# A change to a kernel

A Trainium2 kernel in raw Bass. Each change is traced through the code before it is run; then its result is given, and at the end why.

## The inputs

From the reference program:

~~~python
D_MODEL = 1024
BATCH = 1
SEQ = 256
DEPTH = 1
GRID_W = 64
ATT_HEADS = 8
ATT_KV_HEADS = 2
ATT_HEAD_DIM = 64
ATT_WIDTH = ATT_HEADS * ATT_HEAD_DIM
ATT_KV_WIDTH = ATT_KV_HEADS * ATT_HEAD_DIM
Q_BLOCK = 128
ROPE_THETA = 10000.0
HG_HEADS = 4
HG_DK = 128
HG_DV = 128
HG_WIDTH_K = HG_HEADS * HG_DK
HG_WIDTH_V = HG_HEADS * HG_DV
HG_CHUNK = 64
N_BRANCH = 2
IN_SPLITS = (ATT_WIDTH, ATT_KV_WIDTH, ATT_KV_WIDTH,
             HG_WIDTH_K, HG_WIDTH_K, HG_WIDTH_K, HG_WIDTH_V, HG_WIDTH_V,
             N_BRANCH * D_MODEL)
IN_WIDTH = sum(IN_SPLITS)
PEER_HEADS = 8
PEER_NKEYS = 128
PEER_N_EXPERTS = PEER_NKEYS * PEER_NKEYS
PEER_DKEY = 256
PEER_TOPK = 16
PEER_TOKEN_BLOCK = 128
PLE_DIM = 256
EPS = 1e-6
ATTN_WIDTH = D_MODEL // 2
ATTN_HEAD_DIM = 64
N_ATTN_HEADS = ATTN_WIDTH // ATTN_HEAD_DIM
MLSTM_WIDTH = D_MODEL - ATTN_WIDTH
N_MLSTM_HEADS = 4
MLSTM_HEAD_DIM = MLSTM_WIDTH // N_MLSTM_HEADS
MLSTM_CHUNK = 64
CONV_WIDTH = 4
ATTN_BLOCK = 128
N_MOD = 6
def setup_inputs(seed=0):
    out = dict(first_inputs(seed))
    for name, value in second_inputs(seed + 1).items():
        if name != "x":
            out[name + "_2"] = value
    return out
def setup_inputs(seed=0):
    import zlib
    import numpy as np
    out = dict(_drawn_inputs(seed))
    spreads = {}
    factors = {'norm_mix': 2.936,
     'q_norm': 8.0,
     'k_norm': 8.0,
     'hg_lb_raw': 5.286,
     'hg_out_norm': 3.672,
     'norm_ple': 66.32,
     'g_mix_2': 4.669,
     'b_conv_2': 31.896,
     'b_igate_2': 64.0,
     'q_norm_g_2': 8.0,
     'k_norm_g_2': 8.0,
     'mlstm_norm_g_2': 30.745,
     'g_ffn_2': 12.958,
     'norm_ffn': 3.111}
    for name, (base, spread) in spreads.items():
        noise = np.random.default_rng([zlib.crc32(name.encode()), seed]).standard_normal(out[name].shape)
        drawn = base * np.exp(spread * noise) if base else spread * noise
        out[name] = __import__('jax').numpy.asarray(drawn.astype(out[name].dtype))
    for name, factor in factors.items():
        out[name] = (out[name] * factor).astype(out[name].dtype)
    return out
~~~

## The kernel

This version passes the check below. Parts that the changes do not touch are left out, as marked.

~~~python
from contextlib import ExitStack
import numpy as np
import concourse.bass as bass
from concourse import mybir
F32 = mybir.dt.float32
U32 = mybir.dt.uint32
U8 = mybir.dt.uint8
ALU = mybir.AluOpType
ACT = mybir.ActivationFunctionType
AX = mybir.AxisListType.X
P = 128
S = 256
NB = S // P
D = 1024
KD = D // P
EPS = 1e-6
HD = 64
AH, AKV = 8, 2
GH = 4
LEVELS = 8
PH = 8
TOPK = 16
NKEYS = 128
SLOTS = PH * TOPK
HALF = 8
U_RING, V_RING, DIAG_RING = 8, 8, 8
FF = 2816
FC = FF // P
NEG = -3.0e38
W_SLOTS = 3
TILE = KD * 512
ADA_PARTS = (0, 1, 2, 3, 6, 7, 8, 9, 4, 5, 10, 11)
LATE = 9
EARLY = 6
ADA_AT = {0: 3, 2: 4, 4: 5}
PLE_SCALE, PLE_TURN, PLE_GATE, PLE_ADD = PH + 2, PH + 4, PH + 6, PH + 7
SEARCH_END = 6
GELU_C = 0.7978845608028654
C_ROPE = 0
C_LOGC = C_ROPE + NB * 64
C_TRI = C_LOGC + NB * S
C_IOTA = C_TRI + S
C_IDENT = C_IOTA + TOPK
C_SEL = C_IDENT + P
C_ONE = C_SEL + GH * P
C_END = C_ONE + 1
L_LB = 0
L_CONV = 16
L_CONVB = 48
L_C = 56
L_IF = 64
L_MIX, L_PLE = 66, 74
L_ADA = 82
L_GAIN2 = 114
L_EPS = 130
L_END = 131
def tile_list():
    ada = [(f"ada{i}", KD, 512, "w_ada", 0, 512 * ADA_PARTS[i]) for i in range(12)]
    t, at = [ada[0]], 0
    for n, w in (("q", 512), ("kv", 256), ("hq", 512), ("hf", 512), ("hb", 512), ("hi", 512), ("hg", 512),
                 ("g0", 512), ("g1", 512), ("g2", 512), ("g3", 512)):
        t.append(("in_" + n, KD, w, "w_in", 0, at))
        at += w
    t += ada[1:EARLY]
    t += [("up_att", 4, D, "w_up_att", 0, 0), ("up_hg", 4, D, "w_up_hg", 0, 0)]
    t += [(f"out{i}", KD, 512, "w_out", 0, 512 * i) for i in range(2)]
    t += [(f"peer_q{i}", KD, 512, "peer_wq", 0, 512 * i) for i in range(4)]
    t += [("peer_q0b", KD, 512, "peer_wq", 0, 0), ("ple_proj", 2, D, "ple_proj", 0, 0)]
    t += ada[EARLY:]
    t += [(f"ple{i}", KD, 512, "ple_gate", 0, 512 * i) for i in range(2)]
    t += [("in2_" + n, KD, 512, "w_in_2", 0, 512 * i) for i, n in enumerate(("q", "k", "v", "qm", "km"))]
# ... lines 72 to 77 left out
    t += [(f"down{i}", min(4, FC - 4 * i), D, "w_down", 512 * i, 0) for i in range(6)]
    return t
TILES = tile_list()
TILE_NO = {t[0]: n for n, t in enumerate(TILES)}
def ada_products(i):
    return [(f"ada{i}",)] + ([("ada_col", i - 1)] if i not in (0, 1, EARLY) and i <= 8 else [])
def product_list():
    def turned(n):
        return [(n, b, h) for b in range(NB) for h in range(2)]
    def half(n, b):
        return [(n, b, h) for h in range(2)]
    def rows(n):
        return [(n, b) for b in range(NB)]
    def cols(n, halves=2):
        return [(n, h) for h in range(halves)]
    p = [("ada0",)] + turned("n1T") + [("ada_col", 0)]
    p += rows("in_q") + rows("in_kv") + cols("in_hq") + cols("in_hf") + cols("in_hb")
# ... lines 95 to 103 left out
    for n, lv in enumerate(reversed(range(LEVELS))):
        for i in range(made, ADA_AT.get(n, made)):
            p += ada_products(i)
        made = ADA_AT.get(n, made)
        p += [("g_A", lv, b, d) for d in range(2) for b in (range(NB) if lv < LEVELS - 1 else [0])]
    p += [("g_O", 0), ("g_O", 1)] + ada_products(EARLY - 1)
    p += [("g_OT", 0), ("g_OT", 1), ("ada_col", EARLY - 1)]
    p += [(n, b, h) for b in range(NB) for h in range(2) for n in ("up_att", "up_hg")]
    p += turned("mT") + rows("out0") + rows("out1")
    p += half("n2T", 0) + [("peer_q0", 0), ("peer_q1", 0), ("keys", 0, 0), ("peer_q2", 0), ("keys", 0, 1)]
    p += half("n2T", 1) + [("peer_q3", 0), ("keys", 0, 2), ("keys", 0, 3)]
    p += [("peer_q1", 1), ("peer_q2", 1), ("keys", 1, 1), ("peer_q3", 1), ("keys", 1, 2), ("peer_q0b", 1)]
    p += [("keys", 1, 3), ("keys", 1, 0)]
    p += [("ple_proj", b, h) for b in range(NB) for h in range(2)]
    for i in range(EARLY, 12):
        p += ada_products(i)
    p += half("experts", 0) + half("n3T", 0) + [("ple0", 0), ("ple1", 0)] + half("experts", 1)
    p += half("n4T", 0) + [("in2_q", 0)] + half("n3T", 1) + [("ple0", 1), ("ple1", 1), ("in2_k", 0)]
    p += half("n4T", 1) + [("in2_q", 1), ("in2_k", 1)] + rows("in2_v") + cols("in2_qm") + cols("in2_km")
    p += [("d_qT", b) for b in range(NB)] + [("d_kT", b) for b in range(NB)] + [("in2_if",)] + rows("in2_vm")
    p += [("d_S", b, i, g) for b in range(NB) for i in range(2) for g in range(2)] + rows("in2_og")
    p += [("m_cols",), ("m_M", 0), ("m_M", 1)] + [("m_S", h) for h in range(GH)]
    p += [("d_PT", 0, 0, q) for q in range(2)] + [("d_Y", 0)]
    p += [("d_PT", 1, sb, q) for sb in range(NB) for q in range(2)]
    for b in range(NB):
        p += [("m_num", b), ("m_den", b)]
    p += [("d_Y", 1)]
    p += half("catT", 0) + [("out2_0", 0)] + half("catT", 1) + [("out2_0", 1)] + rows("out2_1") + turned("n5T")
    for i in range(6):
        for n in (f"gate{i}", f"up{i}"):
            p += cols(n, 2 if i < 5 else 1)
    p += [("down", b, h) for b in range(NB) for h in range(2)]
    return p
PLAN = {name: n for n, name in enumerate(product_list())}
def two_blocks(nc, a, out):
    with ExitStack() as ctx:
        def sb(name, cols, dt=F32):
            return ctx.enter_context(nc.sbuf_tensor(name, [P, cols], dt))
        def sem(name):
            return ctx.enter_context(nc.semaphore(name))
        x_t = sb("x_t", NB * D)
        big = sb("big", 30720)
        rows2 = sb("rows2", 2 * D)
        const = sb("const", C_END)
        lmask = sb("lmask", LEVELS * 2 * P, U8)
        gqk = sb("gqk", 10 * HD)
# ... lines 150 to 160 left out
        wring = sb("wring", W_SLOTS * TILE)
        c_rep_t = sb("c_rep", KD * P)
        ps = ctx.enter_context(nc.psum_tensor("ps", [P, 8, 512], F32))
        def at(t, lo, n):
            return t[:, lo:lo + n]
        x = x_t[:, :].rearrange("p (b d) -> p b d", b=NB)
        c_rep = c_rep_t[:, :].rearrange("p (c n) -> p c n", c=KD)
        hT = at(big, 0, KD * S).rearrange("p (c t) -> p c t", c=KD)
        gts = at(big, 2048, 4096).rearrange("p (b n) -> p b n", b=NB)
# ... lines 170 to 176 left out
        AT = at(big, 14848, 2048).rearrange("p (s h t) -> p s h t", s=NB, h=GH)
# ... lines 178 to 181 left out
        R = 20480
# ... lines 183 to 190 left out
        E = [at(big, R, 2048), rows2[:, :]]
        qd = [at(big, R + 2048 + 4096 * i, 2048).rearrange("p (d n) -> p d n", d=2) for i in range(2)]
        kd = [at(big, R + 4096 + 4096 * i, 2048).rearrange("p (d n) -> p d n", d=2) for i in range(2)]
        o_t = at(big, R, 1024).rearrange("p (b n) -> p b n", b=NB)
        o_sq = at(big, R + 1024, 512)
        merged = at(big, R + 2048, 2048).rearrange("p (b n) -> p b n", b=NB)
        tmp = at(big, R + 4096, 512)
        h2T = [at(big, lo, D).rearrange("p (c t) -> p c t", c=KD) for lo in (0, 26624)]
        pqT = [at(big, lo, 2048).rearrange("p (n t) -> p n t", n=16) for lo in (2048, 20480)]
        sc = [at(big, lo, 2048).rearrange("p (n k) -> p n k", n=16) for lo in (6144, 16384)]
        cand = at(big, 18432, 2048).rearrange("p (h i j) -> p h i j", h=PH, i=TOPK)
        hot = at(big, 18432, 2048)
        mod = at(big, 20480, 2 * D).rearrange("p (j d) -> p j d", j=2)
        ada_rows = [at(big, 512 * (i % 4) if 0 < i < EARLY else 22528 + 512 * (i % 2), 512) for i in range(8)]
        subkeys = at(big, 12288, 2 * PH * NKEYS)
        top_v = at(big, 23552, 256).rearrange("p (n k) -> p n k", n=16)
        top_i = at(big, 23808, 256).bitcast(U32).rearrange("p (n k) -> p n k", n=16)
        top_f = at(big, 24064, 256).rearrange("p (h s k) -> p h s k", h=PH, s=2)
        best_v = at(big, 24320, 128).rearrange("p (h k) -> p h k", h=PH)
        best_i = at(big, 24448, 128).bitcast(U32).rearrange("p (h k) -> p h k", h=PH)
        pos_u = at(big, 24576, 256).bitcast(U32).rearrange("p (s n) -> p s n", s=2)
        pos_f = at(big, 24832, 256).rearrange("p (s n) -> p s n", s=2)
        part = at(big, 25088, 256).rearrange("p (s n) -> p s n", s=2)
        two_in = at(big, 25344, 512)
        cut = at(rows2, D, 512)
        two_v = at(big, 25856, 2 * TOPK).rearrange("p (n k) -> p n k", n=2)
# ... lines 217 to 237 left out
        DT1 = at(big, 17408, 512).rearrange("p (h t) -> p h t", h=GH)
        gl = at(big, 17920, 2560).rearrange("p (r t) -> p r t", r=10)
        cat = at(big, 26624, 2048).rearrange("p (b n) -> p b n", b=NB)
        hm_sq = at(big, 17920, 512)
        gT = at(big, 2048, FC * S).rearrange("p (c t) -> p c t", c=FC)
        ff_e = at(big, 7680, 512)
        tmp2 = at(big, 19456, 1024)
        h3T = at(big, 16384, KD * S).rearrange("p (c t) -> p c t", c=KD)
        ident = at(const, C_IDENT, P)
        iota = at(const, C_IOTA, TOPK)
        tri = at(const, C_TRI, S)
        one = at(const, C_ONE, 1)
        eps = at(lane, L_EPS, 1)
        lbs = at(small, 0, 24)
        lb, one_lb = at(small, 24, 8), at(small, 32, 8)
        mx1, sum1 = at(small, 40, 16), at(small, 56, 16)
        g_max, g_sum = at(small, 72, 8), at(small, 80, 8)
        mx2, sum2 = at(small, 88, 16), at(small, 104, 16)
        mcols, emt, den = at(small, 120, 16), at(small, 136, 8), at(small, 144, 8)
        a_dot = at(small, 152, HALF)
        ge = [at(small, 160 + 8 * i, HALF) for i in range(4)]
        w_now = at(small, 192, 2 * HALF)
        c_e, c_s = at(small, 208, 8), at(small, 216, 8)
        modc = at(small, 224, 4 * KD)
        product_done = sem("product_done")
# ... lines 263 to 294 left out
        def bank(name, n=512, lo=0):
            return ps[:, PLAN[name] % 8, lo:lo + n]
        def wait_product(eng, *name):
            eng.wait_ge(product_done, PLAN[name] + 1)
        def wait_moved(eng, *name):
            eng.wait_ge(bank_emptied[PLAN[name] % 8], PLAN[name] // 8 + 1)
        def emptied(*name):
            return bank_emptied[PLAN[name] % 8]
        STATS = [(n, b) for n in ("norm0", "a", "g", "norm1") for b in range(NB)]
        STATS += [("norm2", 0), ("norm3", 0), ("norm2", 1), ("norm3", 1)]
        STATS += [(n, b) for n in ("da", "m", "norm4") for b in range(NB)]
        STAT = [{"a": 10, "g": 4, "da": 16, "m": 4}.get(n, 1) for n, _ in STATS]
        STAT_AT = [sum(STAT[:i]) for i in range(len(STAT))]
        A_STAT, G_STAT, DA_STAT, M_STAT = (STATS.index((n, 0)) for n in ("a", "g", "da", "m"))
        GROUPED = [n for n, w in enumerate(STAT) if w > 1]
        def norm_stat(k, b):
            return STATS.index((f"norm{k}", b))
        def stat(t, n):
            return t[:, STAT_AT[n]:STAT_AT[n] + STAT[n]]
        block = ctx.enter_context(nc.Block())
        @block.sync
        def _(sp):
            sp.dma_start(lane[:, :], a["lane"]).then_inc(lane_landed, 16)
            sp.dma_start(x, a["x"].rearrange("(b p) d -> p b d", p=P)).then_inc(x_landed, 16)
            for n, (name, k, w, src, r0, c0) in enumerate(TILES):
# ... lines 320 to 332 left out
                if n == 0:
                    sp.dma_start(const[:, :], a["const"]).then_inc(const_landed, 16)
                    sp.dma_start(gqk[:, 0:512].rearrange("p (h n) -> p h n", h=AH),
                                 a["q_norm"].partition_broadcast(P).unsqueeze(1).to_broadcast([P, AH, HD]))\
# ... lines 337 to 349 left out
        def _(pe):
            made = [0]
            def reserved(*name):
                n = PLAN[name]
                pe.wait_ge(bank_emptied[n % 8], n // 8)
                return ps[:, n % 8, :]
            def begin(*name):
                n = PLAN[name]
                assert n == made[0], (name, n, made[0])
                made[0] += 1
                if n >= 8:
                    pe.wait_ge(bank_emptied[n % 8], n // 8)
                return ps[:, n % 8, :]
            def tile(name, k, w):
                n = TILE_NO[name]
                pe.wait_ge(tile_landed[n % W_SLOTS], 16 * (n // W_SLOTS + 1))
                slot = n % W_SLOTS * TILE
                return wring[:, slot:slot + k * w].rearrange("p (c n) -> p c n", c=k)
            def turn(name, src, blocks=range(NB)):
                for b in blocks:
                    for h in range(2):
                        o = begin(name, b, h)
                        for c in range(4):
                            last = nc.tensor.transpose(o[:, c * P:(c + 1) * P],
                                                       src[:, b, (4 * h + c) * P:(4 * h + c + 1) * P], ident)
                        last.then_inc(product_done, 1)
            def by_rows(name, lhs, k=KD, w=512, wide=512, blocks=range(NB)):
                wt = tile(name, k, wide)
                for b in blocks:
                    for c0 in range(0, wide, w):
                        o = begin(*((name, b) if wide == w else (name, b, c0 // w)))
                        for c in range(k):
                            last = nc.tensor.matmul(o[:, 0:w], lhs[:, c, b * P:(b + 1) * P], wt[:, c, c0:c0 + w],
                                                    start=(c == 0), stop=(c == k - 1))
                        last.then_inc(product_done, 1)
            def by_cols(name, w=512):
                wt = tile(name, KD, w)
                for h in range(w // 256):
                    o = begin(name, h)
                    for c2 in range(2):
                        for c in range(KD):
                            n0 = (2 * h + c2) * P
                            last = nc.tensor.matmul(o[:, c2 * S:(c2 + 1) * S], wt[:, c, n0:n0 + P], hT[:, c, :],
                                                    start=(c == 0), stop=(c == KD - 1))
                    last.then_inc(product_done, 1)
            def wait_turned(name, blocks=range(NB)):
                for b in blocks:
                    for h in range(2):
                        wait_moved(pe, name, b, h)
            def ada_part(i):
                wt = tile(f"ada{i}", KD, 512)
                o = begin(f"ada{i}")
                for c in range(KD):
                    last = nc.tensor.matmul(o, c_rep[:, c, :], wt[:, c, :], start=(c == 0), stop=(c == KD - 1))
                last.then_inc(product_done, 1)
                if i not in (0, 1, EARLY) and i <= 8:
                    ada_col(i - 1)
            def ada_col(i):
                wait_moved(pe, f"ada{i}")
                o = begin("ada_col", i)
                for n in range(4):
                    last = nc.tensor.matmul(o[:, n:n + 1], ada_rows[i][:, n * P:(n + 1) * P], ident[:, 0:1],
                                            start=True, stop=True)
                last.then_inc(product_done, 1)
            pe.wait_ge(c_ready, 1)
            ada_part(0)
            pe.wait_ge(const_landed, 16)
            pe.wait_ge(h_ready, 2)
            turn("n1T", h_t)
            ada_col(0)
            wait_turned("n1T")
            by_rows("in_q", hT)
            by_rows("in_kv", hT, w=256, wide=256)
            for n in ("in_hq", "in_hf", "in_hb"):
                by_cols(n)
            for n in ("in_hi", "in_hg", "in_g0", "in_g1", "in_g2", "in_g3"):
                by_rows(n, hT)
            pe.wait_ge(a_rot, 2)
            for b in range(NB):
                o = begin("a_qT", b)
                for j in range(4):
                    last = nc.tensor.transpose(o[:, j * P:(j + 1) * P], qn[:, b, j * P:(j + 1) * P], ident)
                last.then_inc(product_done, 1)
            o = begin("a_kT")
            for b in range(NB):
                last = nc.tensor.transpose(o[:, b * P:(b + 1) * P], qn[:, b, 512:640], ident)
            last.then_inc(product_done, 1)
            wait_moved(pe, "a_qT", 0)
            wait_moved(pe, "a_qT", 1)
            wait_moved(pe, "a_kT")
            for b in range(NB):
                for i in range(2):
                    for g in range(AKV):
                        o = begin("a_S", b, i, g)
                        r = slice(g * HD, (g + 1) * HD)
                        for j in range(2):
                            last = nc.tensor.matmul(o[:, j * S:(j + 1) * S], a_qT[r, 2 * i + j, b * P:(b + 1) * P],
                                                    a_kT[r, :], start=True, stop=True)
                        last.then_inc(product_done, 1)
            for b in range(NB):
                pe.wait_ge(a_probs, 8 * b + 8)
                for s_b in range(NB):
                    for q in range(2):
                        o = begin("a_PT", b, s_b, q)
                        for i in range(4):
                            last = nc.tensor.transpose(o[:, i * P:(i + 1) * P],
                                                       a_P[:, b, 4 * q + i, s_b * P:(s_b + 1) * P], ident)
                        last.then_inc(product_done, 1)
                for s_b in range(NB):
# ... lines 459 to 516 left out
            for b in range(NB):
                for h in range(2):
                    for name, lhs, wt in (("up_att", yT, wa), ("up_hg", oT, wh)):
                        o = begin(name, b, h)
                        for c in range(4):
                            last = nc.tensor.matmul(o, lhs[:, c, b * P:(b + 1) * P], wt[:, c, h * 512:(h + 1) * 512],
                                                    start=(c == 0), stop=(c == 3))
                        last.then_inc(product_done, 1)
# ... lines 525 to 529 left out
            def turn_query(b):
                pe.wait_ge(h_ready, 3 + b)
                turn("n2T", h_t, [b])
            def query(name, b):
                wt = tile(name, KD, 512)
                o = begin(name, b)
                for n in range(4):
                    for c in range(KD):
                        last = nc.tensor.matmul(o[:, n * P:(n + 1) * P], wt[:, c, n * P:(n + 1) * P], h2T[b][:, c, :],
                                                start=(c == 0), stop=(c == KD - 1))
                last.then_inc(product_done, 1)
            def score(b, q):
                wait_moved(pe, "peer_q0b" if b and q == 0 else f"peer_q{q}", b)
                o = begin("keys", b, q)
                for i in range(4):
                    n = 4 * q + i
                    last = nc.tensor.matmul(o[:, i * P:(i + 1) * P], pqT[b][:, n, :], subkeys[:, n * P:(n + 1) * P],
                                            start=True, stop=True)
                last.then_inc(product_done, 1)
            turn_query(0)
# ... lines 550 to 562 left out
            query("peer_q2", 1)
            score(1, 1)
            query("peer_q3", 1)
            score(1, 2)
            query("peer_q0b", 1)
            score(1, 3)
            score(1, 0)
            pe.sem_inc(v_free, V_RING)
            pe.wait_ge(pT_landed, 16)
            by_rows("ple_proj", pT, k=2, w=512, wide=D)
            for i in range(EARLY, LATE):
                ada_part(i)
            def experts(head, banks, closing=False):
                for j in range(TOPK):
                    pe.wait_ge(diag_built, head * TOPK + j + 1)
                    pe.wait_ge(v_landed[j % V_RING], (head * (TOPK // V_RING) + j // V_RING + 1) * 16)
                    for h in range(2):
                        last = nc.tensor.matmul(banks[h], diag[:, j % DIAG_RING, :],
                                                v_ring[:, j % V_RING, h * 512:(h + 1) * 512],
                                                start=False, stop=(closing and j == TOPK - 1), skip_group_check=True)
                    last.then_inc(v_free, 1)
            def residual(b, banks):
                for h in range(2):
                    nc.tensor.matmul(banks[h], ident, x[:, b, h * 512:(h + 1) * 512], start=True, stop=False,
                                     skip_group_check=True)
            banks = [reserved("experts", 0, h) for h in range(2)]
            residual(0, banks)
            for i in range(LATE, 12):
                with pe.Fori(0 if i == LATE else i - LATE + 1, i - LATE + 2) as head:
                    experts(head, banks)
                ada_part(i)
            with pe.Fori(12 - LATE + 1, PH - 1) as head:
                experts(head, banks)
            experts(PH - 1, banks, closing=True)
            for h in range(2):
                begin("experts", 0, h)
            pe.wait_ge(v_free, SLOTS + V_RING)
            pe.sem_inc(product_done, 2)
            banks = [reserved("experts", 1, h) for h in range(2)]
            residual(1, banks)
            with pe.Fori(PH, PLE_SCALE) as head:
                experts(head, banks)
            pe.wait_ge(h_ready, 5)
            turn("n3T", h_t, [0])
            with pe.Fori(PLE_SCALE, PLE_TURN) as head:
                experts(head, banks)
# ... lines 609 to 611 left out
            with pe.Fori(PLE_TURN, 2 * PH - 1) as head:
                experts(head, banks)
            experts(2 * PH - 1, banks, closing=True)
            for h in range(2):
                begin("experts", 1, h)
# ... lines 617 to 637 left out
            for name, lo in (("d_qT", 0), ("d_kT", 512)):
                for b in range(NB):
                    o = begin(name, b)
                    for j in range(4):
                        last = nc.tensor.transpose(o[:, j * P:(j + 1) * P], qk2[:, b, lo + j * P:lo + (j + 1) * P],
                                                   ident)
                    last.then_inc(product_done, 1)
            wt = tile("in2_if", KD, 8)
            o = begin("in2_if")
            for g in range(2):
# ... lines 648 to 686 left out
            def probs_turned(b):
                pe.wait_ge(d_probs, 8 * b + 8)
                P2 = (d_P0, d_P1)[b]
                for s_b in range(b + 1):
                    for q in range(2):
                        o = begin("d_PT", b, s_b, q)
                        for i in range(4):
                            last = nc.tensor.transpose(o[:, i * P:(i + 1) * P],
                                                       P2[:, 4 * q + i, s_b * P:(s_b + 1) * P], ident)
                        last.then_inc(product_done, 1)
            def attended(b):
                for s_b in range(b + 1):
                    for q in range(2):
                        wait_moved(pe, "d_PT", b, s_b, q)
                o = begin("d_Y", b)
                for h in range(AH):
                    for s_b in range(b + 1):
                        last = nc.tensor.matmul(o[:, h * HD:(h + 1) * HD], d_PT[:, s_b, h, :],
                                                va[:, s_b, h * HD:(h + 1) * HD], start=(s_b == 0), stop=(s_b == b))
                last.then_inc(product_done, 1)
# ... lines 707 to 711 left out
                def pair(s_b, h):
                    return DT0[:, h, b * P:(b + 1) * P] if s_b == 0 else DT1[:, h, :]
# ... lines 714 to 751 left out
            for i in range(6):
                k = TILES[TILE_NO[f"down{i}"]][1]
                wt = tile(f"down{i}", k, D)
                pe.wait_ge(ff_ready, min(2 * i + 2, FC // 2))
                for n, o in enumerate(outs):
                    b, h = n // 2, n % 2
                    for c in range(k):
                        f = 4 * i + c
                        last = nc.tensor.matmul(o, gT[:, f, b * P:(b + 1) * P], wt[:, c, h * 512:(h + 1) * 512],
                                                start=(f == 0), stop=(f == FC - 1))
                    if i == 5:
# ... lines 763 to 766 left out
        def _(act):
            steps = [0]
            def link(ins):
                steps[0] += 1
                ins.then_inc(act_step, 1)
                act.wait_ge(act_step, steps[0])
            def rsqrt(n):
                act.wait_ge(ms_ready, GROUPED.index(n) + 1)
                link(nc.scalar.activation(stat(lnms, n), stat(ms, n), ACT.Ln))
                nc.scalar.activation(stat(rstd, n), stat(lnms, n), ACT.Exp, scale=-0.5).then_inc(rstd_ready, 1)
            def rms(k, b):
                n = norm_stat(k, b)
                link(nc.scalar.activation(h_t[:, b, :], x[:, b, :], ACT.Square, accum_out=stat(ms, n)))
                link(nc.scalar.activation(stat(lnms, n), stat(ms, n), ACT.Ln, bias=eps, scale=1.0 / D))
                nc.scalar.activation(stat(rstd, n), stat(lnms, n), ACT.Exp, scale=-0.5).then_inc(rstd_ready, 1)
            def move(dst, *name, n=512, src=None):
                wait_product(act, *name)
                nc.scalar.activation(dst, bank(name, n) if src is None else src, ACT.Copy).then_inc(emptied(*name), 1)
            def move_turned(name):
                for b in range(NB):
                    for h in range(2):
                        o = PLAN[(name, b, h)] % 8
                        move(hT[:, 4 * h:4 * h + 4, b * P:(b + 1) * P], name, b, h,
                             src=ps[:, o, :].rearrange("p (c t) -> p c t", c=4))
            def ada_moves(i):
                if i < 8:
                    move(ada_rows[i], f"ada{i}")
                else:
                    move(mod[:, (i - 8) // 2, (i % 2) * 512:(i % 2 + 1) * 512], f"ada{i}")
                if i not in (0, 1, EARLY) and i <= 8:
                    move(modc[:, 4 * i - 4:4 * i], "ada_col", i - 1, n=4)
            act.wait_ge(lane_landed, 16)
            nc.scalar.activation(c_e, lane[:, L_C:L_C + KD], ACT.Tanh, scale=0.5).then_inc(c_exp, 1)
            act.wait_ge(lb_sub, 1)
            nc.scalar.activation(lbs[:, 0:16], lbs[:, 0:16], ACT.Exp).then_inc(lb_exp, 1)
            act.wait_ge(x_landed, 16)
            for b in range(NB):
                rms(0, b)
            move(ada_rows[0], "ada0")
            move(modc[:, 0:4], "ada_col", 0, n=4)
            rsqrt(A_STAT)
            rsqrt(A_STAT + 1)
# ... lines 809 to 817 left out
            for b in range(NB):
                move(hi[:, b, :], "in_hi", b)
            for b in range(NB):
                wait_product(act, "in_hg", b)
# ... lines 822 to 831 left out
            for b in range(NB):
                o = PLAN[("a_qT", b)] % 8
                move(a_qT[:, :, b * P:(b + 1) * P], "a_qT", b, src=ps[:, o, :].rearrange("p (c t) -> p c t", c=4))
            move(a_kT, "a_kT", n=S)
            act.wait_ge(mask_packed, 1)
            for b in range(NB):
# ... lines 838 to 860 left out
            for b in range(NB):
                rsqrt(G_STAT + b)
            ada_moves(EARLY - 1)
            for b in range(NB):
                o = PLAN[("g_OT", b)] % 8
                move(oT[:, :, b * P:(b + 1) * P], "g_OT", b, src=ps[:, o, :].rearrange("p (c t) -> p c t", c=4))
            move(modc[:, 4 * EARLY - 4:4 * EARLY], "ada_col", EARLY - 1, n=4)
            move_turned("mT")
            def query_turned(b):
                for h in range(2):
                    o = PLAN[("n2T", b, h)] % 8
                    move(h2T[b][:, 4 * h:4 * h + 4, :], "n2T", b, h, src=ps[:, o, :].rearrange("p (c t) -> p c t", c=4))
            def query_out(name, b):
                q = int(name[6])
                o = PLAN[(name, b)] % 8
                move(pqT[b][:, 4 * q:4 * q + 4, :], name, b, src=ps[:, o, :].rearrange("p (c t) -> p c t", c=4))
            def scores_out(b, q):
                o = PLAN[("keys", b, q)] % 8
                move(sc[b][:, 4 * q:4 * q + 4, :], "keys", b, q, src=ps[:, o, :].rearrange("p (c t) -> p c t", c=4))
            act.wait_ge(x_whole, 1)
            rms(1, 0)
# ... lines 882 to 898 left out
            query_out("peer_q0b", 1)
            scores_out(1, 3)
            scores_out(1, 0)
            def best(b):
                act.wait_ge(best_ready, b + 1)
                nc.scalar.activation(best_v, best_v, ACT.Exp).then_inc(best_exp, 1)
            for b in range(NB):
                for h in range(2):
                    move(pp[:, b, h * 512:(h + 1) * 512], "ple_proj", b, h)
            best(0)
            for i in range(EARLY, LATE):
                ada_moves(i)
            def spread(head):
                for half in range(2):
                    act.wait_ge(gelu_in, 2 * head + half + 1)
                    nc.scalar.activation(ge[1], ge[0], ACT.Tanh, scale=GELU_C).then_inc(gelu_exp, 1)
                    act.wait_ge(w_ready, 2 * head + half + 1)
                    for j in range(HALF):
                        act.wait_ge(v_free, head * TOPK + half * HALF + j + 1 + V_RING - DIAG_RING)
                        nc.scalar.activation(diag[:, j, :], ident, ACT.Copy,
                                             scale=w_now[:, half * HALF + j:half * HALF + j + 1])\
                          .then_inc(diag_built, 1)
            with act.Fori(0, SEARCH_END) as head:
                spread(head)
            best(1)
            for i in range(LATE, 12):
                ada_moves(i)
            with act.Fori(SEARCH_END, PH) as head:
                spread(head)
            def whole(b):
                for h in range(2):
                    move(x[:, b, h * 512:(h + 1) * 512], "experts", b, h)
                for h in range(2):
                    wait_moved(act, "experts", b, h)
                rms(2, b)
            def ple_tanh(b):
                for i in range(2):
                    wait_product(act, f"ple{i}", b)
                    if b:
                        act.wait_ge(ple_done, i + 1)
                    nc.scalar.activation(tmp2[:, i * 512:(i + 1) * 512], bank((f"ple{i}", b)), ACT.Tanh, scale=0.5)\
                      .then_inc(ple_exp, 1)
# ... lines 941 to 956 left out
            for b in range(NB):
                move(va[:, b, :], "in2_v", b)
            for c in range(2):
                act.wait_ge(conv_done, c + 1)
                nc.scalar.activation(silu_e[:, 4 * c:4 * c + 4, :], qkm[:, 4 * c:4 * c + 4, :], ACT.Tanh, scale=0.5)\
                  .then_inc(conv_exp, 1)
            for name, dst in (("d_qT", d_qT), ("d_kT", d_kT)):
                for b in range(NB):
                    o = PLAN[(name, b)] % 8
                    move(dst[:, :, b * P:(b + 1) * P], name, b, src=ps[:, o, :].rearrange("p (c t) -> p c t", c=4))
            act.wait_ge(m_abs, 1)
            link(nc.scalar.activation(gl[0:GH, 2, :], gl[0:GH, 2, :], ACT.Exp))
            nc.scalar.activation(gl[0:GH, 2, :], gl[0:GH, 2, :], ACT.Ln, bias=1.0).then_inc(m_log, 1)
            for b in range(NB):
                move(vm[:, b, :], "in2_vm", b)
            for b in range(NB):
                P2 = (d_P0, d_P1)[b]
# ... lines 974 to 1008 left out
        def _(pool):
            steps = [0]
            def link(ins):
                steps[0] += 1
                ins.then_inc(pool_step, 1)
                pool.wait_ge(pool_step, steps[0])
            pool.wait_ge(mask_landed, 16)
            nc.gpsimd.tensor_copy(lmask[:, :], lmask_f).then_inc(mask_packed, 1)
            pool.wait_ge(g_scanned, 1)
            nc.gpsimd.tensor_tensor(ksum, kk[:, 0, :], kk[:, 1, :], ALU.add).then_inc(g_ks, 1)
            nc.gpsimd.memset(at(big, 14848, 2048), 0.0).then_inc(g_zeroed, 1)
            wait_product(pool, "a_YT", 1)
            for i in range(2):
                nc.gpsimd.memset(at(big, R + 2048 + 4096 * i, 4096), 0.0).then_inc(g_zeroed, 1)
            wait_moved(pool, "g_O", 0)
            pool.dma_start(gain, a["norm_ffn"].partition_broadcast(P)).then_inc(gain_landed, 16)
            wait_product(pool, "mT", 0, 0)
            pool.dma_start(pT, a["pT"].rearrange("(c p) t -> p c t", p=P)).then_inc(pT_landed, 16)
            pool.wait_ge(indexed, 1)
            wait_product(pool, "keys", 0, 3)
            def copy_idx(g):
                where = g[1] * HALF
                nc.gpsimd.tensor_copy(idx_now[:, g[1] % 4 * HALF:(g[1] % 4 + 1) * HALF],
                                      idx_t[:, bass.ds(g[0] * HALF + where, HALF)]).then_inc(idx_copied, 1)
                pool.wait_ge(idx_copied, g[0] + g[1] + 1)
            def gather(ring, table, j, g, free, landed):
                pool.wait_ge(free, (g[0] + g[1]) * HALF + j + 1)
                pool.sem_inc(slot_granted, 1)
                where = g[1] % 4 * HALF + j
                pool.indirect_dma_start(ring[:, j, :], None, table,
                                        bass.IndirectOffsetOnAxis(idx_now[:, where:where + 1], 0))\
                    .then_inc(landed[j], 16)
            def fetch(first, n, last=False):
                if not last:
                    copy_idx((first, n + 1))
                for j in range(HALF):
                    if not last:
                        gather(u_ring, a["peer_u"], j, (first, n + 1), u_free, u_landed)
                    gather(v_ring, a["peer_v"], j, (first, n), v_free, v_landed)
            copy_idx((0, 0))
            for j in range(HALF):
                gather(u_ring, a["peer_u"], j, (0, 0), u_free, u_landed)
            wait_product(pool, "keys", 1, 0)
            with pool.Fori(0, PH // 2 - 1) as pair:
                for n in range(4):
                    fetch(pair * 4, n)
            for i in range(8):
                wait_moved(pool, "ada_col", i)
            for i in range(8, 12):
                wait_moved(pool, f"ada{i}")
            link(nc.gpsimd.tensor_tensor(modc, modc, lane[:, L_ADA:L_ADA + 4 * KD], ALU.add))
            for j in range(2):
                scale = modc[:, (2 * j + 1) * KD:(2 * j + 2) * KD]
                link(nc.gpsimd.tensor_scalar(scale, scale, 1.0, None, ALU.add))
                link(nc.gpsimd.tensor_tensor(scale, scale, lane[:, L_GAIN2 + j * KD:L_GAIN2 + (j + 1) * KD], ALU.mult))
            pool.sem_inc(modc_ready, 1)
            pool.wait_ge(indexed, NB)
            with pool.Fori(PH // 2 - 1, PH - 1) as pair:
                for n in range(4):
                    fetch(pair * 4, n)
            for n in range(4):
                fetch(4 * (PH - 1), n, last=(n == 3))
            wait_product(pool, "experts", NB - 1, 1)
            for j in range(2):
                pool.dma_start(scratch_row, a["b_ada"][(3 * j + 2) * D:(3 * j + 3) * D].partition_broadcast(P))\
                    .then_inc(row_landed, 16)
                pool.wait_ge(row_landed, 16 * (j + 1))
                last = nc.gpsimd.tensor_tensor(mod[:, j, :], mod[:, j, :], scratch_row, ALU.add)
                if j == 0:
                    link(last)
            last.then_inc(mod_ready, 1)
        @block.vector
        def _(dve):
            steps = [0]
            def link(ins):
                steps[0] += 1
                ins.then_inc(dve_step, 1)
                dve.wait_ge(dve_step, steps[0])
# ... lines 1087 to 1089 left out
            def mean(n, width):
                ts(stat(ms, n), stat(ms, n), 1.0 / width, EPS, ALU.mult, ALU.add).then_inc(ms_ready, 1)
            def group_squares(n, src, sq, groups, width):
                link(tt(sq, src, src, ALU.mult))
                link(nc.vector.tensor_reduce(stat(ms, n), sq.rearrange("p (g n) -> p g n", g=groups), AX, ALU.add))
                mean(n, width)
            def scale(k, b, gain_row=None):
                dve.wait_ge(rstd_ready, norm_stat(k, b) + 1)
                r = stat(rstd, norm_stat(k, b))
                if gain_row is None:
                    ts(h_t[:, b, :], x[:, b, :], r, None, ALU.mult).then_inc(h_ready, 1)
                else:
                    stt(h_t[:, b, :], x[:, b, :], r, gain_row, ALU.mult, ALU.mult).then_inc(h_ready, 1)
            def turned(name, b, to, gain_cols, shift_cols=None):
                for h in range(2):
                    wait_product(dve, name, b, h)
                    dst = to[:, 4 * h:4 * h + 4, b * P:(b + 1) * P]
                    last = tt(dst, heads(bank((name, b, h)), 4),
                              gain_cols[:, 4 * h:4 * h + 4].unsqueeze(2).to_broadcast([P, 4, P]), ALU.mult)
                    if shift_cols is not None:
                        link(last)
                        last = tt(dst, dst, shift_cols[:, 4 * h:4 * h + 4].unsqueeze(2).to_broadcast([P, 4, P]),
                                  ALU.add)
                    last.then_inc(emptied(name, b, h), 1)
            def heads(t, n):
                return t.rearrange("p (h n) -> p h n", h=n)
            def sigmoid(t):
                link(ts(t, t, 1.0, None, ALU.add))
                link(nc.vector.reciprocal(t, t))
# ... lines 1119 to 1121 left out
            link(tt(c_s, c_e, lane[:, L_C:L_C + KD], ALU.mult))
            nc.vector.tensor_copy(c_rep, c_s.unsqueeze(2).to_broadcast([P, KD, P])).then_inc(c_ready, 1)
            r0, r1 = lane[:, L_LB:L_LB + 8], lane[:, L_LB + 8:L_LB + 16]
            link(tt(lbs[:, 16:24], r0, r1, ALU.max))
# ... lines 1126 to 1221 left out
            def masked(mask, dst, *name):
                wait_product(dve, *name)
                nc.vector.copy_predicated(dst, mask.unsqueeze(1).to_broadcast([P, GH, P]), heads(bank(name), GH))\
                  .then_inc(emptied(*name), 1)
            def level_mask(lv, d):
                return lmask[:, (2 * lv + d) * P:(2 * lv + d + 1) * P]
            def differences(n):
                m = 1 << (LEVELS - 1 - n)
                p4 = Pc.rearrange("p d (g s m) -> p (d g) s m", s=2, m=m)
                e4 = E[n % 2].rearrange("p (g s m) -> p g s m", s=2, m=m)
                ref = p4[:, :, 0, m - 1:m].to_broadcast([P, 2 * GH * S // (2 * m), m])
                tt(e4[:, :, 0, :], ref, p4[:, :, 0, :], ALU.subtract)
                tt(e4[:, :, 1, :], p4[:, :, 1, :], ref, ALU.subtract).then_inc(g_diff, 1)
# ... lines 1235 to 1318 left out
            def top16(values, indices, src, spare):
                link(nc.vector.max(values[:, 0:8], src))
                link(nc.vector.match_replace(spare, values[:, 0:8], src, NEG))
                nc.vector.max_index(indices[:, 0:8], values[:, 0:8], src)
                link(nc.vector.max(values[:, 8:16], spare))
                return nc.vector.max_index(indices[:, 8:16], values[:, 8:16], spare)
            def candidates():
                nc.vector.tensor_copy(top_f.rearrange("p h s k -> p (h s k)"), top_i.rearrange("p n k -> p (n k)"))
                v4 = top_v.rearrange("p (h s) k -> p h s k", s=2)
                link(tt(cand, v4[:, :, 0, :].unsqueeze(3).to_broadcast([P, PH, TOPK, TOPK]),
                        v4[:, :, 1, :].unsqueeze(2).to_broadcast([P, PH, TOPK, TOPK]), ALU.add))
# ... lines 1330 to 1374 left out
                def chain(ins, k):
                    ins.then_inc(gelu_step, 1)
                    dve.wait_ge(gelu_step, g * 4 + k)
# ... lines 1378 to 1388 left out
                def chain(ins, k):
                    ins.then_inc(search_step, 1)
                    dve.wait_ge(search_step, piece * 6 + k)
                    dve.sem_inc(search_go, 1)
# ... lines 1393 to 1423 left out
            def ple_add(b):
                for i in range(2):
                    n = (f"ple{i}", b)
                    c = slice(i * 512, (i + 1) * 512)
                    t = tmp2[:, i * 512:(i + 1) * 512]
                    dve.wait_ge(ple_exp, 2 * b + i + 1)
                    dve.sem_inc(emptied(*n), 1)
                    link(stt(t, t, 1.0, pp[:, b, c], ALU.add, ALU.mult))
                    stt(x[:, b, c], t, 0.5, x[:, b, c], ALU.mult, ALU.add).then_inc(ple_done, 1)
                dve.wait_ge(ple_done, 2 * b + 2)
                dve.sem_inc(x_whole, 1)
# ... lines 1435 to 1452 left out
            def qk_out(n, b):
                i = ("in2_q", "in2_k").index(n)
                wait_product(dve, n, b)
                nc.vector.tensor_copy(qk2[:, b, i * 512:(i + 1) * 512], bank((n, b))).then_inc(emptied(n, b), 1)
# ... lines 1457 to 1542 left out
            def attention_out(b):
                s8 = sum2[:, 8 * b:8 * b + 8]
                dve.wait_ge(d_probs, 8 * b + 8)
                link(nc.vector.reciprocal(s8, s8))
                wait_product(dve, "d_Y", b)
                tt(heads(cat[:, b, 0:512], AH), heads(bank(("d_Y", b)), AH), s8.unsqueeze(2).to_broadcast([P, AH, HD]),
                   ALU.mult).then_inc(cat_ready, 1)
                dve.wait_ge(cat_ready, 2 * b + 1)
                dve.sem_inc(emptied("d_Y", b), 1)
# ... lines 1552 to 1565 left out
            def mlstm_out(b):
                hm = cat[:, b, 512:1024]
                dve.wait_ge(rstd_ready, M_STAT + b + 1)
                link(tt(heads(hm, GH), heads(hm, GH), stat(rstd, M_STAT + b).unsqueeze(2).to_broadcast([P, GH, P]),
                        ALU.mult))
                link(stt(hm, hm, 0.5, g_m[:, :], ALU.mult, ALU.mult))
                wait_moved(dve, "in2_og", b)
                stt(hm, ogs[:, b, :], 1.0, hm, ALU.add, ALU.mult).then_inc(cat_ready, 1)
# ... lines 1574 to 1583 left out
            def gated_add(src, gate_row, b, c, t, factor):
                link(stt(t, src, factor, gate_row[:, c], ALU.mult, ALU.mult))
                return tt(x[:, b, c], x[:, b, c], t, ALU.add)
# ... lines 1587 to 1615 left out
            for b in range(NB):
                for h in range(2):
                    wait_product(dve, "down", b, h)
                    if b == 1 and h == 0:
                        dve.wait_ge(x_ready, 1)
                    last = gated_add(bank(("down", b, h)), mod[:, 1, :], b, slice(h * 512, (h + 1) * 512),
                                     tmp2[:, h * 512:(h + 1) * 512], 0.5)
                last.then_inc(x_ready, 1)
def kernel(**inputs):
# ... lines 1625 to 1651 left out
        np.full((P, 1), EPS, np.float32)], axis=1)
    pos = np.arange(S)
    inv = 10000.0 ** (-np.arange(16, dtype=np.float32) / 16)
    ang = np.stack([(pos // 64)[:, None] * inv, (pos % 64)[:, None] * inv], axis=1).astype(np.float32)
    const = np.zeros((P, C_END), np.float32)
    rope = np.stack([np.cos(ang), np.sin(ang)], axis=1).reshape(NB, P, 64)
    const[:, C_ROPE:C_LOGC] = rope.transpose(1, 0, 2).reshape(P, -1)
    back = pos[:, None] - pos[None, :]
    count = sum(((back >= 0) & (back <= w) & (back % d == 0)).astype(int) for w, d in ((128, 1), (512, 4), (2048, 16)))
    logc = np.where(count > 0, np.log(np.maximum(count, 1)), -1e30).astype(np.float32)
    const[:, C_LOGC:C_TRI] = logc.reshape(NB, P, S).transpose(1, 0, 2).reshape(P, -1)
    const[:, C_TRI:C_IOTA] = np.where(pos[None, :] >= np.arange(P)[:, None], 0.0, -1e30)
    const[:, C_IOTA:C_IDENT] = np.arange(TOPK)
    const[:, C_IDENT:C_SEL] = np.eye(P)
    for h in range(GH):
        const[h, C_SEL + h * P:C_SEL + (h + 1) * P] = 1.0
    const[:, C_ONE] = 1.0
    arrays["const"] = const
    lmask = np.zeros((P, LEVELS, 2, P), np.float32)
    s_, t_ = np.arange(P)[:, None], np.arange(P)[None, :]
    for lv in range(LEVELS - 1):
        m = 1 << lv
        same = s_ // (2 * m) == t_ // (2 * m)
        lmask[:, lv, 0] = same & (s_ // m % 2 == 0) & (t_ // m % 2 == 1)
        lmask[:, lv, 1] = same & (s_ // m % 2 == 1) & (t_ // m % 2 == 0)
    lmask[:, LEVELS - 1, 0] = s_ == t_
    arrays["lmask"] = lmask.reshape(P, -1)
    nc = bacc.Bacc("TRN2", target_bir_lowering=False, num_devices=1)
    sent, a = {}, {}
    for name, v in arrays.items():
        v = np.ascontiguousarray(v)
        sent[f"in_{name}"] = v
        a[name] = nc.dram_tensor(f"in_{name}", v.shape, mybir.dt.from_np(v.dtype), kind="ExternalInput").ap()
    out = nc.dram_tensor("out", (S, D), F32, kind="ExternalOutput").ap()
    two_blocks(nc, a, out)
    r = run_bass_kernel_spmd(nc, [sent], core_ids=[0])
    return r.results[0]["out"].reshape(1, S, D)
~~~

## The check

Each version is built for the chip and then run in the instruction-level simulator with its race detector on. The run must end, and the outputs must be finite and agree with the reference within bounds. A version can fail by a data race, a semaphore race, a deadlock, NaN or inf, wrong values, a read of memory that it has not written, or a refusal by the build. The simulator fills memory that was never written with NaN and refuses most reads of bytes that still belong to an earlier tile.

## Change 1, to the kernel above

~~~diff
--- before.py
+++ after.py
@@ -43,7 +43,8 @@
 C_IDENT = C_IOTA + TOPK
 C_SEL = C_IDENT + P
 C_ONE = C_SEL + GH * P
-C_END = C_ONE + 1
+C_GROUP = C_ONE + 1
+C_END = C_GROUP + P
 L_LB = 0
 L_CONV = 16
 L_CONVB = 48
@@ -115,8 +116,9 @@
     p += [("peer_q1", 1), ("peer_q2", 1), ("keys", 1, 1), ("peer_q3", 1), ("keys", 1, 2), ("peer_q0b", 1)]
     p += [("keys", 1, 3), ("keys", 1, 0)]
     p += [("ple_proj", b, h) for b in range(NB) for h in range(2)]
-    for i in range(EARLY, 12):
+    for i in range(EARLY, LATE):
         p += ada_products(i)
+    p += [("ada_row", 8)] + [(f"ada{i}",) for i in range(LATE, 12)] + [("ada_row", i) for i in range(LATE, 12)]
     p += half("experts", 0) + half("n3T", 0) + [("ple0", 0), ("ple1", 0)] + half("experts", 1)
     p += half("n4T", 0) + [("in2_q", 0)] + half("n3T", 1) + [("ple0", 1), ("ple1", 1), ("in2_k", 0)]
     p += half("n4T", 1) + [("in2_q", 1), ("in2_k", 1)] + rows("in2_v") + cols("in2_qm") + cols("in2_km")
@@ -201,6 +203,8 @@
         cand = at(big, 18432, 2048).rearrange("p (h i j) -> p h i j", h=PH, i=TOPK)
         hot = at(big, 18432, 2048)
         mod = at(big, 20480, 2 * D).rearrange("p (j d) -> p j d", j=2)
+        def mod_part(i):
+            return mod[:, (i - 8) // 2, (i % 2) * 512:(i % 2 + 1) * 512]
         ada_rows = [at(big, 512 * (i % 4) if 0 < i < EARLY else 22528 + 512 * (i % 2), 512) for i in range(8)]
         subkeys = at(big, 12288, 2 * PH * NKEYS)
         top_v = at(big, 23552, 256).rearrange("p (n k) -> p n k", n=16)
@@ -247,6 +251,7 @@
         iota = at(const, C_IOTA, TOPK)
         tri = at(const, C_TRI, S)
         one = at(const, C_ONE, 1)
+        group_sum = at(const, C_GROUP, P)
         eps = at(lane, L_EPS, 1)
         lbs = at(small, 0, 24)
         lb, one_lb = at(small, 24, 8), at(small, 32, 8)
@@ -400,7 +405,8 @@
                 wt = tile(f"ada{i}", KD, 512)
                 o = begin(f"ada{i}")
                 for c in range(KD):
-                    last = nc.tensor.matmul(o, c_rep[:, c, :], wt[:, c, :], start=(c == 0), stop=(c == KD - 1))
+                    q = slice(c % 4 * 32, c % 4 * 32 + 32)
+                    last = nc.tensor.matmul(o[q, :], c_rep[:, c, 0:32], wt[:, c, :], start=(c < 4), stop=(c >= 4))
                 last.then_inc(product_done, 1)
                 if i not in (0, 1, EARLY) and i <= 8:
                     ada_col(i - 1)
@@ -408,9 +414,13 @@
                 wait_moved(pe, f"ada{i}")
                 o = begin("ada_col", i)
                 for n in range(4):
-                    last = nc.tensor.matmul(o[:, n:n + 1], ada_rows[i][:, n * P:(n + 1) * P], ident[:, 0:1],
+                    last = nc.tensor.matmul(o[:, n:n + 1], ada_rows[i][:, n * P:(n + 1) * P], group_sum[:, 0:1],
                                             start=True, stop=True)
                 last.then_inc(product_done, 1)
+            def ada_row(i):
+                wait_moved(pe, f"ada{i}")
+                o = begin("ada_row", i)
+                nc.tensor.matmul(o, group_sum, mod_part(i), start=True, stop=True).then_inc(product_done, 1)
             pe.wait_ge(c_ready, 1)
             ada_part(0)
             pe.wait_ge(const_landed, 16)
@@ -572,6 +582,7 @@
             by_rows("ple_proj", pT, k=2, w=512, wide=D)
             for i in range(EARLY, LATE):
                 ada_part(i)
+            ada_row(8)
             def experts(head, banks, closing=False):
                 for j in range(TOPK):
                     pe.wait_ge(diag_built, head * TOPK + j + 1)
@@ -593,6 +604,8 @@
                 ada_part(i)
             with pe.Fori(12 - LATE + 1, PH - 1) as head:
                 experts(head, banks)
+            for i in range(LATE, 12):
+                ada_row(i)
             experts(PH - 1, banks, closing=True)
             for h in range(2):
                 begin("experts", 0, h)
@@ -792,7 +805,7 @@
                 if i < 8:
                     move(ada_rows[i], f"ada{i}")
                 else:
-                    move(mod[:, (i - 8) // 2, (i % 2) * 512:(i % 2 + 1) * 512], f"ada{i}")
+                    move(mod_part(i), f"ada{i}")
                 if i not in (0, 1, EARLY) and i <= 8:
                     move(modc[:, 4 * i - 4:4 * i], "ada_col", i - 1, n=4)
             act.wait_ge(lane_landed, 16)
@@ -908,6 +921,7 @@
             best(0)
             for i in range(EARLY, LATE):
                 ada_moves(i)
+            move(mod_part(8), "ada_row", 8)
             def spread(head):
                 for half in range(2):
                     act.wait_ge(gelu_in, 2 * head + half + 1)
@@ -925,6 +939,8 @@
                 ada_moves(i)
             with act.Fori(SEARCH_END, PH) as head:
                 spread(head)
+            for i in range(LATE, 12):
+                move(mod_part(i), "ada_row", i)
             def whole(b):
                 for h in range(2):
                     move(x[:, b, h * 512:(h + 1) * 512], "experts", b, h)
@@ -1054,8 +1070,6 @@
                     fetch(pair * 4, n)
             for i in range(8):
                 wait_moved(pool, "ada_col", i)
-            for i in range(8, 12):
-                wait_moved(pool, f"ada{i}")
             link(nc.gpsimd.tensor_tensor(modc, modc, lane[:, L_ADA:L_ADA + 4 * KD], ALU.add))
             for j in range(2):
                 scale = modc[:, (2 * j + 1) * KD:(2 * j + 2) * KD]
@@ -1069,6 +1083,8 @@
             for n in range(4):
                 fetch(4 * (PH - 1), n, last=(n == 3))
             wait_product(pool, "experts", NB - 1, 1)
+            for i in range(8, 12):
+                wait_moved(pool, "ada_row", i)
             for j in range(2):
                 pool.dma_start(scratch_row, a["b_ada"][(3 * j + 2) * D:(3 * j + 3) * D].partition_broadcast(P))\
                     .then_inc(row_landed, 16)
@@ -1666,6 +1682,7 @@
     for h in range(GH):
         const[h, C_SEL + h * P:C_SEL + (h + 1) * P] = 1.0
     const[:, C_ONE] = 1.0
+    const[0:P:32, C_GROUP:C_END] = 1.0
     arrays["const"] = const
     lmask = np.zeros((P, LEVELS, 2, P), np.float32)
     s_, t_ = np.arange(P)[:, None], np.arange(P)[None, :]
~~~

### Trace

1. The hunks in order.
 - `C_GROUP`/`C_END`: `const` widens by 128 fp32, which is 512 bytes per partition.
 - `product_list`: ada6..ada8 are as before, then `("ada_row", 8)`, ada9..ada11, `("ada_row", 9..11)`, then experts 0.
 - `mod_part(i)`: names the same 512-column slices of `mod`.
 - `group_sum`: a view [128, 128] of `const`.
 - `ada_part`: each of 8 matmuls uses 32 stationary columns and writes quadrant `c % 4`.
 - `ada_col`: the moving operand becomes `group_sum[:, 0:1]`.
 - `ada_row`: new product, `group_sum` against `mod_part(i)`.
 - PE stream: `ada_row(8)` before the experts, rows 9..11 before head 7.
 - ACT stream: four moves from the new banks into `mod_part`.
 - Pool: four waits removed before `modc`, four added after `experts` 1.
 - Host: ones in rows 0, 32, 64, 96 of the group columns.

2. Arithmetic of `ada_part`. For c = 0, q = 0:32 with start; c = 1, 32:64 with start; c = 3, 96:128 with start; c = 4 returns to 0:32 with start False and stop True; c = 7 closes 96:128. Quadrant j holds parts j and j+4 of the K sum. `c_rep` is a broadcast along its last dimension, so columns 0:32 are equal and all 32 rows of a quadrant agree. Does the start of c = 1 clear c = 0's written bits? The Trainium skill's PSUM page gives the zero region as the bank times the quadrants written, and calls groups in different quadrants of one bank independent. So c = 4 adds onto c = 0.

3. Legality of that matmul. lhsT is [128, 32], rhs [128, 512], out 32 partitions × 512 fp32 in one bank. Output starts are 0, 32, 64, 96; the skill's TensorE page lists exactly these as column tile starts, and one row tile covers all of K. Only column tiles differ, so no two row tiles share the bank. Whether the group check accepts four open groups in separate quadrants without `skip_group_check` is not shown; the hardware rule permits them.

4. Recombination. `ada_col` computes, for each column, the sum over partitions of `ada_rows` × `group_sum[:, 0]`, which selects rows 0, 32, 64, 96: all eight K parts once. `ada_row` with `group_sum` as lhsT gives every output partition the same sum, so `mod_part` is again replicated over 128 rows. All 128 rows of each ada bank are written before ACT copies them, so no unwritten row multiplies a zero into NaN.

5. Who writes `group_sum` before its first read? The const DMA. `ada_part(0)` does not use it; `pe.wait_ge(const_landed, 16)` stands before `ada_col(0)`. That closes every later PE use.

6. Plan order against PE order. Let k be the number of `ada_row` 8. The plan: ada8 k-2, ada_col 7 k-1, row 8 k, ada9 k+1, ada10 k+2, ada11 k+3, rows 9..11 k+4..k+6, experts k+7, k+8. PE begins ada8, ada_col 7, `ada_row(8)`, then in the loop ada9, ada10, ada11, after the Fori the rows 9, 10, 11, then `begin("experts", 0, h)`. The assertion in `begin` holds for each.

7. Do early-reserved expert banks collide with the products between? Experts hold banks (k+7)%8 and k%8; k+1..k+6 are the other six. `reserved("experts", 0, 1)` waits for `ada_row` 8 to be emptied, and ACT does that in `move(mod_part(8), "ada_row", 8)` before any `spread`. The other bank's last user is ada_col 7, moved before. Starts in k+1..k+6 clear no bits of the expert banks.

8. Next round of banks. With E = k+7, n3T takes E+2, E+3 after ada9 and ada10; ple0 and ple1 follow ada11 and row 9; experts 1 takes E+6, E+7 after rows 10 and 11. PE's `reserved` for experts 1 waits for ACT's moves of rows 10 and 11, which come before `whole(0)`. Every new product is emptied exactly once, so the n//8 counts remain true. All later products shift by 4, which keeps parity and groups of four.

9. Is there a cycle around head 7? PE runs heads 0,1, ada9, head 2, ada10, head 3, ada11, heads 4..6, then `ada_row(9)`. That waits for the move of ada9, issued by ACT after spread 0..5 and `best(1)`, before spread 6. Head 6 needs spread 6 anyway, so the moves are past. Row 9's bank was last ada7's, row 10's ada_col 6's, row 11's ada8's: all emptied. ACT may be blocked in spread 7's second half on `v_free`, which needs PE in head 7; PE reaches it without any ACT step after spread 6. The rows' results wait in their banks. No cycle.

10. Memory order on `mod_part(i)`. ACT copies ada i; PE waits on `bank_emptied` and reads; ACT's second write waits for the row product. Chained both ways. The region 20480:22528 also held `pqT[1]`, read by keys 1, whose products precede ada8. Each ACT move reads a bank that PE cannot rewrite until its emptied increment.

11. Pool. The removed waits covered `mod` only among the operands printed nearby: the `modc` work reads `modc` and `lane`. The eight `ada_col` waits remain, and they include column 7. Could the earlier `modc_ready` expose anything? `modc` has no later ACT writer, and `wait_ge(indexed, NB)` still guards the gathers. The final additions to `mod` now follow waits on all four row moves, and `mod_ready` follows those. A target such as k//8+1 may already be exceeded by later bank users, but those cannot start until the row was emptied, so a larger count implies it.

12. `product_done`. Rows 9..11 increment before experts' closing `sem_inc(product_done, 2)`, so the count reaches PLAN+1 for both expert products. SP's tile-release lines are left out; tile names and their products are unchanged.

13. Space. The growth is 512 bytes per partition; the allocations on the left-out lines prevent forming a total, though the printed ones alone are already large. This stays a small risk.

14. Weighing. No fault is found on a printed line. The riskiest accesses are the four quadrant groups in one bank, closed by per-quadrant zero regions, and the in-place rewrite of `mod_part`, closed by `wait_moved(pe, ...)` and `wait_product`. What remains is the group checks, or a build refusal over the start at partition 96 or space. The forecast is that the version passes.

Verdict before the run: it passes the check (chance of passing: 82 in 100).

### Result

The version passed the check. It also gave the right result on a Trainium2 chip.

## Why change 1 passed

A near version deadlocked:

~~~text
DeadlockException: Deadlock detected!
simulate(): machine quiescent with 26 timeline(s) still parked — deadlock:
  core 0 I-128: parked on SemWait { wait: SyncWait { sync_type: semaphore, id: 100, ant_name: Some("product_done"), wait_mode: sem_ge_imm, wait_value: Some(143), wait_reg: None }, receive_overhead_ns: 0 }
  core 0 I-1418: parked on SemWait { wait: SyncWait { sync_type: semaphore, id: 107, ant_name: Some("bank_emptied6"), wait_mode: sem_ge_imm, wait_value: Some(18), wait_reg: None }, receive_overhead_ns: 29 }
[cut]
~~~

From that version to this one:

~~~diff
--- before.py
+++ after.py
@@ -117,7 +117,7 @@
     p += [("keys", 1, 3), ("keys", 1, 0)]
     p += [("ple_proj", b, h) for b in range(NB) for h in range(2)]
-    for i in range(EARLY, 12):
+    for i in range(EARLY, LATE):
         p += ada_products(i)
-    p += [("ada_row", i) for i in range(8, 12)]
+    p += [("ada_row", 8)] + [(f"ada{i}",) for i in range(LATE, 12)] + [("ada_row", i) for i in range(LATE, 12)]
     p += half("experts", 0) + half("n3T", 0) + [("ple0", 0), ("ple1", 0)] + half("experts", 1)
     p += half("n4T", 0) + [("in2_q", 0)] + half("n3T", 1) + [("ple0", 1), ("ple1", 1), ("in2_k", 0)]
@@ -583,4 +583,5 @@
             for i in range(EARLY, LATE):
                 ada_part(i)
+            ada_row(8)
             def experts(head, banks, closing=False):
                 for j in range(TOPK):
@@ -604,5 +605,5 @@
             with pe.Fori(12 - LATE + 1, PH - 1) as head:
                 experts(head, banks)
-            for i in range(8, 12):
+            for i in range(LATE, 12):
                 ada_row(i)
             experts(PH - 1, banks, closing=True)
@@ -921,4 +922,5 @@
             for i in range(EARLY, LATE):
                 ada_moves(i)
+            move(mod_part(8), "ada_row", 8)
             def spread(head):
                 for half in range(2):
@@ -938,5 +940,5 @@
             with act.Fori(SEARCH_END, PH) as head:
                 spread(head)
-            for i in range(8, 12):
+            for i in range(LATE, 12):
                 move(mod_part(i), "ada_row", i)
             def whole(b):
~~~

The place most open to breakage is the early reservation of the experts banks. PE runs `banks = [reserved("experts", 0, h) for h in range(2)]` before it makes ada9 to ada11, so whichever product last used those banks must already be made and emptied.

In the near version, `bank_emptied6` >= 18 fits product 150 (8 × 18 + 6), the second experts bank. Product 142, eight earlier, was ada9: the plan ran ada8 140, ada_col 7 141, ada9 to ada11 142 to 144, rows 8 to 11 145 to 148, experts 149 and 150. `reserved` therefore waited for ada9 to be emptied, while PE makes ada9 only after that wait. The other wait that the cut message shows, `product_done` >= 143, is the completion of product 142. Its owner is not named; SP waiting to reuse ada9's tile slot is likely, on left-out lines.

Here product 142 is `("ada_row", 8)`. PE makes it before `reserved`, and ACT empties it with `move(mod_part(8), "ada_row", 8)` before any `spread`, so the count reaches 18. The deciding rule comes from the code: `pe.wait_ge(bank_emptied[n % 8], n // 8)` on one in-order PE program.

The four column groups in one bank are sound by the Trainium skill's PSUM page, whose zero region is bank × quadrants written. The chip run also gave the right result.

The trace in hindsight. The forecast was right. Step 7 decided it: `reserved("experts", 0, 1)` waits for `ada_row` 8, which is made and emptied first. With k = 142 its banks recount to 5 and 6 for experts, and 7, 0, 1, 2, 3, 4 for the six products between. Steps 8 and 9 also recount correctly, including ada7, ada_col 6 and ada8 as the previous users under rows 9, 10 and 11.

The result settles the doubts in steps 3, 13 and 14: the group check, the start at partition 96 and the space all held. Step 12 on tile release and step 13 on the total rested partly on left-out lines.

To carry over. When products are added to a rotating-bank plan with banks reserved ahead of their turn, number the products and check that the one eight places before each reserved one is issued before the reservation, and emptied without needing anything after it.
